# Slot assignment of the squared-activation scratch tiles in the RMS-norm statistics shared by the mixer, FFN and final norms

A Trainium2 kernel in Tile, reviewed for correctness before it was run.

## The reference

~~~python
import jax, jax.numpy as jnp
from jax import lax
import numpy as np
D_MODEL = 1024
BATCH = 1
SEQ = 1024
DEPTH = 2
N_MIXERS = 2
HG_HEADS = 8
HG_DK = D_MODEL // HG_HEADS
HG_DV = D_MODEL // HG_HEADS
HG_KDIM = HG_HEADS * HG_DK
HG_VDIM = HG_HEADS * HG_DV
HG_CHUNK = 64
N_HGRN = (DEPTH + 1) // 2
LRU_WIDTH = D_MODEL
LRU_BLOCKS = 4
LRU_BW = LRU_WIDTH // LRU_BLOCKS
CONV_WIDTH = 4
LRU_C = 8.0
N_LRU = DEPTH // 2
D_FF = ((8 * D_MODEL // 3 + 255) // 256) * 256
EPS = 1e-6
kernel_name = "hgrn2_rglru_interleaved_trunk"
def rmsnorm(x, w):
    xf = x.astype(jnp.float32)
    y = xf * lax.rsqrt(jnp.mean(xf * xf, axis=-1, keepdims=True) + EPS) * w.astype(jnp.float32)
    return y.astype(x.dtype)
def hgrn2_mixer(h, w_in, lb, norm_w, w_out):
    B, S, _ = h.shape
    C = HG_CHUNK
    nc = S // C
    proj = h @ w_in
    q, fl, v, g = jnp.split(proj, [HG_KDIM, 2 * HG_KDIM, 2 * HG_KDIM + HG_VDIM], axis=-1)
    q = jax.nn.silu(q.astype(jnp.float32))
    fl = fl.astype(jnp.float32)
    lbv = lb.astype(jnp.float32)
    log_f = jnp.logaddexp(jnp.log(lbv), jnp.log1p(-lbv) + jax.nn.log_sigmoid(fl))
    k = (1.0 - lbv) * jax.nn.sigmoid(-fl)
    def to_chunks(t, d):
        return t.reshape(B, nc, C, HG_HEADS, d).transpose(1, 0, 3, 2, 4)
    qc = to_chunks(q, HG_DK)
    kc = to_chunks(k, HG_DK)
    vc = to_chunks(v.astype(jnp.float32), HG_DV)
    bc = jnp.cumsum(to_chunks(log_f, HG_DK), axis=3)
    causal = jnp.tril(jnp.ones((C, C), dtype=bool))[:, :, None]
    def step(state, inp):
        qb, kb, vb, bb = inp
        rel = bb[:, :, :, None, :] - bb[:, :, None, :, :]
        decay = jnp.exp(jnp.where(causal, rel, -jnp.inf))
        scores = jnp.einsum('bhtk,bhtsk,bhsk->bhts', qb, decay, kb)
        o = jnp.einsum('bhts,bhsv->bhtv', scores, vb) + jnp.einsum('bhtk,bhkv->bhtv', qb * jnp.exp(bb), state)
        b_last = bb[:, :, -1, :]
        state = jnp.exp(b_last)[..., None] * state + jnp.einsum(
            'bhsk,bhsv->bhkv', kb * jnp.exp(b_last[:, :, None, :] - bb), vb)
        return state, o
    s0 = jnp.zeros((B, HG_HEADS, HG_DK, HG_DV), jnp.float32)
    _, oc = lax.scan(step, s0, (qc, kc, vc, bc))
    o = oc.transpose(1, 0, 3, 2, 4).reshape(B, S, HG_HEADS, HG_DV)
    o = o * lax.rsqrt(jnp.mean(o * o, axis=-1, keepdims=True) + EPS) * norm_w.astype(jnp.float32)
    o = o.reshape(B, S, HG_VDIM) * jax.nn.silu(g.astype(jnp.float32))
    return o.astype(h.dtype) @ w_out
def rglru_mixer(h, w_in, conv_w, conv_b, wa, ba, wx, bx, lam, w_out):
    B, S, _ = h.shape
    proj = h @ w_in
    y, u = jnp.split(proj, [LRU_WIDTH], axis=-1)
    y = jax.nn.gelu(y.astype(jnp.float32))
    u = u.astype(jnp.float32)
    u_pad = jnp.pad(u, ((0, 0), (CONV_WIDTH - 1, 0), (0, 0)))
    cw = conv_w.astype(jnp.float32)
    uc = conv_b.astype(jnp.float32)
    for tap in range(CONV_WIDTH):
        uc = uc + u_pad[:, tap:tap + S, :] * cw[tap]
    ub = uc.reshape(B, S, LRU_BLOCKS, LRU_BW)
    r = jax.nn.sigmoid(jnp.einsum('bsnc,ncd->bsnd', ub, wa.astype(jnp.float32)).reshape(B, S, LRU_WIDTH)
                       + ba.astype(jnp.float32))
    ig = jax.nn.sigmoid(jnp.einsum('bsnc,ncd->bsnd', ub, wx.astype(jnp.float32)).reshape(B, S, LRU_WIDTH)
                        + bx.astype(jnp.float32))
    log_a = -LRU_C * r * jax.nn.softplus(-lam.astype(jnp.float32))
    a = jnp.exp(log_a)
    b_in = jnp.sqrt(-jnp.expm1(2.0 * log_a)) * (ig * uc)
    def combine(left, right):
        a1, b1 = left
        a2, b2 = right
        return a1 * a2, a2 * b1 + b2
    _, hs = lax.associative_scan(combine, (a, b_in), axis=1)
    return (hs * y).astype(h.dtype) @ w_out
def swiglu(h, w_in, w_out):
    gate, up = jnp.split(h @ w_in, [D_FF], axis=-1)
    return (jax.nn.silu(gate) * up) @ w_out
def setup_inputs(seed: int = 0) -> dict:
    key = jax.random.key(seed)
    ks = jax.random.split(key, 24)
    f32 = jnp.float32
    D = D_MODEL
    def nrm(k, shape, fan_in):
        return jax.random.normal(k, shape, f32) * (fan_in ** -0.5)
    x = jax.random.normal(ks[0], (BATCH, SEQ, D), f32)
    norm_mix = 1.0 + 0.02 * jax.random.normal(ks[1], (DEPTH, D), f32)
    norm_ffn = 1.0 + 0.02 * jax.random.normal(ks[2], (DEPTH, D), f32)
    norm_final = 1.0 + 0.02 * jax.random.normal(ks[3], (D,), f32)
    hgrn_w_in = nrm(ks[4], (N_HGRN, D, 2 * HG_KDIM + 2 * HG_VDIM), D)
    hgrn_lb = 0.1 * jax.random.normal(ks[5], (N_HGRN + 1, HG_KDIM), f32)
    hgrn_norm = 1.0 + 0.02 * jax.random.normal(ks[6], (N_HGRN, HG_DV), f32)
    hgrn_w_out = nrm(ks[7], (N_HGRN, HG_VDIM, D), HG_VDIM)
    lru_w_in = nrm(ks[8], (N_LRU, D, 2 * LRU_WIDTH), D)
    lru_conv_w = nrm(ks[9], (N_LRU, CONV_WIDTH, LRU_WIDTH), CONV_WIDTH)
    lru_conv_b = 0.01 * jax.random.normal(ks[10], (N_LRU, LRU_WIDTH), f32)
    lru_wa = nrm(ks[11], (N_LRU, LRU_BLOCKS, LRU_BW, LRU_BW), LRU_BW)
    lru_ba = 0.01 * jax.random.normal(ks[12], (N_LRU, LRU_WIDTH), f32)
    lru_wx = nrm(ks[13], (N_LRU, LRU_BLOCKS, LRU_BW, LRU_BW), LRU_BW)
    lru_bx = 0.01 * jax.random.normal(ks[14], (N_LRU, LRU_WIDTH), f32)
    a0 = jax.random.uniform(ks[15], (N_LRU, LRU_WIDTH), f32, 0.9, 0.999)
    s = a0 ** (1.0 / LRU_C)
    lru_lambda = jnp.log(s) - jnp.log1p(-s)
    lru_w_out = nrm(ks[16], (N_LRU, LRU_WIDTH, D), LRU_WIDTH)
    ffn_w_in = nrm(ks[17], (DEPTH, D, 2 * D_FF), D)
    ffn_w_out = nrm(ks[18], (DEPTH, D_FF, D), D_FF)
    return {"x": x, "norm_mix": norm_mix, "norm_ffn": norm_ffn, "norm_final": norm_final,
            "hgrn_w_in": hgrn_w_in, "hgrn_lb": hgrn_lb, "hgrn_norm": hgrn_norm, "hgrn_w_out": hgrn_w_out,
            "lru_w_in": lru_w_in, "lru_conv_w": lru_conv_w, "lru_conv_b": lru_conv_b,
            "lru_wa": lru_wa, "lru_ba": lru_ba, "lru_wx": lru_wx, "lru_bx": lru_bx,
            "lru_lambda": lru_lambda, "lru_w_out": lru_w_out,
            "ffn_w_in": ffn_w_in, "ffn_w_out": ffn_w_out}
def reference(x, norm_mix, norm_ffn, norm_final, hgrn_w_in, hgrn_lb, hgrn_norm, hgrn_w_out,
              lru_w_in, lru_conv_w, lru_conv_b, lru_wa, lru_ba, lru_wx, lru_bx, lru_lambda, lru_w_out,
              ffn_w_in, ffn_w_out):
    lb_all = jnp.cumsum(jax.nn.softmax(hgrn_lb.astype(jnp.float32), axis=0), axis=0)
    for l in range(DEPTH):
        j = l // N_MIXERS
        hn = rmsnorm(x, norm_mix[l])
        if l % N_MIXERS == 0:
            mix = hgrn2_mixer(hn, hgrn_w_in[j], lb_all[j], hgrn_norm[j], hgrn_w_out[j])
        else:
            mix = rglru_mixer(hn, lru_w_in[j], lru_conv_w[j], lru_conv_b[j], lru_wa[j], lru_ba[j],
                              lru_wx[j], lru_bx[j], lru_lambda[j], lru_w_out[j])
        x = x + mix
        x = x + swiglu(rmsnorm(x, norm_ffn[l]), ffn_w_in[l], ffn_w_out[l])
    return rmsnorm(x, norm_final)
_drawn_inputs = setup_inputs
def setup_inputs(seed=0):
    import zlib
    import numpy as np
    out = dict(_drawn_inputs(seed))
    spreads = {}
    factors = {'norm_ffn': 2.933,
     'norm_final': 27.164,
     'hgrn_lb': 6.736,
     'hgrn_norm': 4.136,
     'lru_ba': 200.0,
     'lru_bx': 64.0,
     'lru_conv_b': 8.0,
     'lru_wa': 3.044}
    for name, (base, spread) in spreads.items():
        noise = np.random.default_rng([zlib.crc32(name.encode()), seed]).standard_normal(out[name].shape)
        drawn = base * np.exp(spread * noise) if base else spread * noise
        out[name] = __import__('jax').numpy.asarray(drawn.astype(out[name].dtype))
    for name, factor in factors.items():
        out[name] = (out[name] * factor).astype(out[name].dtype)
    return out
~~~

## The kernel before

This version deadlocked:

~~~text
DeadlockException: Deadlock detected!
Tile hi_s1_0_1_6414 (needed by I-6416, InstActivation from kernel.py::61) is waiting for a slot of tag 'whi' of pool 'work' (bufs=6); all of that tag's slots are held by hi_a22_0_0_6347, hi_s1_0_0_6310, hi_s2_0_0_6292, hi_s2_0_1_6396, hi_s3_0_0_6327, hi_s4_0_0_6366.
Tile sq_n11_6_6124 (needed by I-6125, InstActivation from kernel.py::61) is waiting for a slot of tag 'A' of pool 'work' (bufs=2); all of that tag's slots are held by c11_0_0_6058, c11_0_1_6116.
Tile raw_fg0_3_6634 (needed by I-6635, InstDMACopy from kernel.py::61) is waiting for a slot of tag 'raw' of pool 'work' (bufs=3); all of that tag's slots are held by raw_fg0_2_6490, raw_fu0_1_6386, raw_fu0_2_6530.
Tile s3_0_2_6534 (needed by I-6537, InstTensorTensor from kernel.py::711) is waiting for a slot of tag 'F' of pool 'work' (bufs=1); all of that tag's slots are held by s3_0_1_6390.
If the tiles on a line above must be live at the same time, raise bufs= for their tag or give some of them another tag.
  line 948, in kernel: with _tile.TileContext(nc) as tc:
~~~

Parts that the change does not touch are left out, as marked.

~~~python
from contextlib import ExitStack
import concourse.bass as bass
import concourse.tile as tile
from concourse import mybir
from concourse.masks import make_identity
from concourse._compat import with_exitstack
F32 = mybir.dt.float32
F32R = mybir.dt.float32r
I32 = mybir.dt.int32
U8 = mybir.dt.uint8
AF = mybir.ActivationFunctionType
ALU = mybir.AluOpType
P = 128
H = 512
EPS = 1e-6
GELU_C = 0.7978845608028654
N_SQ, N_BC, N_OUT = 1400.0, 3000.0, 1500.0
G_LV, G_PK, G_PU, G_PO, LAG = 1300.0, 1000.0, 1500.0, 5500.0, 1000.0
@with_exitstack
def tile_trunk(
    ctx: ExitStack,
    tc: tile.TileContext,
    x: bass.AP,
    norm_mix: bass.AP,
    norm_ffn: bass.AP,
    norm_final: bass.AP,
    hgrn_w_in: bass.AP,
    hgrn_lb: bass.AP,
    hgrn_norm: bass.AP,
    hgrn_w_out: bass.AP,
    lru_w_in: bass.AP,
    lru_conv_w: bass.AP,
    lru_conv_b: bass.AP,
    lru_wa: bass.AP,
    lru_ba: bass.AP,
    lru_wx: bass.AP,
    lru_bx: bass.AP,
    lru_lambda: bass.AP,
    lru_w_out: bass.AP,
    ffn_w_in: bass.AP,
    ffn_w_out: bass.AP,
    out: bass.AP,
    stop: int = 99,
):
    nc = tc.nc
    _, S, D = x.shape
    KT = D // P
    NHALF = S // H
    CPH = H // P
    DFF = ffn_w_out.shape[1]
    NH = hgrn_w_in.shape[2] // (4 * P)
    NB = lru_wa.shape[1]
    cp = ctx.enter_context(tc.tile_pool(name="const", bufs=1))
    sp = ctx.enter_context(tc.tile_pool(name="work", bufs=2))
    ps = ctx.enter_context(tc.tile_pool(name="psum", bufs=8, space=bass.MemoryType.PSUM))
    dp = ctx.enter_context(tc.tile_pool(name="spill", bufs=1, space=bass.MemoryType.DRAM))
    keep = tc.keep_in_program_order
    fix = [True]
    def ordered(f):
        def g(*args, **kwargs):
            ins = f(*args, **kwargs)
            return keep(ins) if fix[0] else ins
        return g
    tt = ordered(nc.vector.tensor_tensor)
    ts = ordered(nc.vector.tensor_scalar)
    stt = ordered(nc.vector.scalar_tensor_tensor)
    vcopy = ordered(nc.vector.tensor_copy)
    act = ordered(nc.scalar.activation)
    dma = ordered(nc.sync.dma_start)
    mm = nc.tensor.matmul
    BUFS = {"slab": 57, "raw": 3, "whi": 6, "wlo": 6, "F": 1}
    def t2k(tag, name, dtype=F32):
        return sp.tile([P, H], dtype, tag=tag, name=name, bufs=BUFS.get(tag, 2))
    def slab(name, dtype=F32):
        return t2k("slab", name, dtype)
    def psb(name):
        return ps.tile([P, H], F32, tag="p", name=name, bufs=8)
    def pe(ins):
        return keep(ins)
    ident = cp.tile([P, P], F32, name="ident")
    make_identity(nc, ident[:])
    ones = cp.tile([P, P], F32, name="ones")
    nc.vector.memset(ones[:], 1.0)
    identi = cp.tile([P, P], U8, name="identi")
    nc.vector.tensor_copy(identi[:], ident[:])
    masks = {}
    for m in (1, 2, 4, 8, 16, 32):
        mf = t2k("D", f"mf{m}")[:, :P]
        nc.gpsimd.memset(mf, 0.0)
        v = mf.rearrange("p (b h m) -> p b h m", h=2, m=m)[:, :, 1, :]
        nc.gpsimd.memset(v, 1.0)
        nb = P // (2 * m)
        nc.gpsimd.affine_select(
            out=v, in_=v, pattern=[[-2 * m, nb], [0, m]], compare_op=ALU.is_ge, fill=0.0, base=0, channel_multiplier=1
        )
        nc.gpsimd.affine_select(
            out=v, in_=v, pattern=[[2 * m, nb], [0, m]], compare_op=ALU.is_ge, fill=0.0, base=m - 1, channel_multiplier=-1
        )
        mi = cp.tile([P, P], U8, name=f"mask{m}")
        nc.gpsimd.tensor_copy(mi[:], mf)
        masks[m] = mi
    xT = [cp.tile([P, S], F32, name=f"xT{d}") for d in range(KT)]
    def half_of(d, half):
        return xT[d][:, half * H : (half + 1) * H]
    ss0 = [cp.tile([P, CPH, 2], F32, name=f"ss0_{half}") for half in range(NHALF)]
    xr = {}
    def load_x(half):
        for j in range(D // H):
            for i in range(CPH):
                t0 = half * H + i * P
                xr[half, i, j] = slab(f"xr{half}_{i}_{j}")
                dma(xr[half, i, j][:], x[0, t0 : t0 + P, j * H : (j + 1) * H])
    def turn_x(half, ds, copy):
        for d in ds:
            pt = psb(f"ptx{half}_{d}")
            dj = (d * P) % H
            for i in range(CPH):
                pe(nc.tensor.transpose(pt[:, i * P : (i + 1) * P], xr[half, i, d * P // H][:, dj : dj + P], ident[:]))
            copy(half_of(d, half), pt[:])
    def square_x(half, i, j):
        junk = t2k("A", f"junk{half}_{i}_{j}")
        act(junk[:], xr[half, i, j][:], AF.Square, accum_out=ss0[half][:, i, j : j + 1])
    def factors_x(half):
        st = sp.tile([P, CPH], F32, tag="st0", name=f"st0_{half}")
        tt(st[:], ss0[half][:, :, 0], ss0[half][:, :, 1], ALU.add)
        return rsqrt(f"n0{half}", st[:], 1.0 / D, CPH)
    def split(name, src, tag="slab", lo_engine=None):
        hi = t2k({"slab": "slab", "w": "whi"}[tag], f"hi_{name}", F32R)
        lo = t2k({"slab": "slab", "w": "wlo"}[tag], f"lo_{name}", F32R)
        act(hi[:], src, AF.Copy)
        (lo_engine.tensor_tensor if lo_engine else tt)(lo[:], src, hi[:], ALU.subtract)
        return hi, lo
    def load(name, src, shape):
        raw = sp.tile(shape, F32, tag="raw", name=f"raw_{name}", bufs=BUFS["raw"])
        dma(raw[:], src)
        return raw
    def w_cols(name, w, c0, tag="w", lo_engine=None):
        raw = load(name, w[:, c0 : c0 + P].rearrange("(k p) f -> p k f", p=P), [P, KT, P])
        res = []
        for j in range(KT // 4):
            hi, lo = split(f"{name}_{j}", raw[:, 4 * j : 4 * j + 4, :].rearrange("p k f -> p (k f)"), tag, lo_engine)
            res += [(hi[:, k * P : (k + 1) * P], lo[:, k * P : (k + 1) * P]) for k in range(4)]
        return res
    def w_row(name, w, r, lo_engine=None, tag="w"):
        raw = load(name, w[r : r + P, :], [P, D])
        res = []
        for j in range(D // H):
            hi, lo = split(f"{name}_{j}", raw[:, j * H : (j + 1) * H], tag, lo_engine)
            res += [(hi[:, k * P : (k + 1) * P], lo[:, k * P : (k + 1) * P]) for k in range(4)]
        return res
    clock = [0.0]
    jobs, cores = [], []
    def step(c):
        try:
            c[1] = clock[0] + next(c[0])
        except StopIteration:
            (cores if c in cores else jobs).remove(c)
    def tick(ns):
        clock[0] += ns
        for c in jobs[:]:
            if c[1] <= clock[0]:
                step(c)
        for c in cores[:2]:
            if c[1] <= clock[0] and (c is cores[0] or cores[0][2]["tail"]):
                step(c)
    def start(gen):
        c = [gen, clock[0]]
        jobs.append(c)
        return c
    def finish(c):
        while c in jobs:
            step(c)
    def gemm(pt, ops, first=True, last=True, skip=False, ns=648):
        n = len(ops)
        for i, ((wh, wl), (xh, xl)) in enumerate(ops):
            st = (first and i == 0, last and i == n - 1)
            pe(mm(pt, wh, xh, start=st[0], stop=False, skip_group_check=skip))
            pe(mm(pt, wh, xl, start=False, stop=False, skip_group_check=skip))
            pe(mm(pt, wl, xh, start=False, stop=st[1], skip_group_check=skip))
            tick(ns)
    def rsqrt(name, src, scale, n):
        m = sp.tile([P, n], F32, tag="rs_m", name=f"rm_{name}")
        ts(m[:], src, scale, EPS, ALU.mult, ALU.add)
        yi = sp.tile([P, n], I32, tag="rs_i", name=f"ri_{name}")
        ts(yi[:], m[:].bitcast(I32), -0.5, 1597463007.0, ALU.mult, ALU.add)
        y = yi[:].bitcast(F32)
        for it in range(3):
            a = sp.tile([P, n], F32, tag="rs_a", name=f"ra_{name}_{it}")
            yn = sp.tile([P, n], F32, tag="rs_y", name=f"ry_{name}_{it}")
            tt(a[:], y, y, ALU.mult)
            stt(a[:], a[:], -0.5, m[:], ALU.mult, ALU.mult)
            stt(yn[:], a[:], 1.5, y, ALU.add, ALU.mult)
            y = yn[:]
        return y
    def norm_stats(name, half):
        st = psb(f"st_{name}")
        for d in range(KT):
            sq = t2k("A", f"sq_{name}_{d}")
            act(sq[:], half_of(d, half), AF.Square)
            yield N_SQ
            for i in range(CPH):
                first = d == 0 and i == 0
                pe(
                    mm(
                        st[:, i : i + 1],
                        sq[:, i * P : (i + 1) * P],
                        ones[:, 0:1],
                        start=first,
                        stop=d == KT - 1,
                        skip_group_check=True,
                    )
                )
        return rsqrt(name, st[:, :CPH], 1.0 / D, CPH)
    def row_scale(name, rs):
        dg = sp.tile([P, CPH, P], F32, tag="slab", name=f"dg_{name}", bufs=BUFS["slab"])
        tt(
            dg[:],
            ident[:].unsqueeze(1).to_broadcast([P, CPH, P]),
            rs.unsqueeze(2).to_broadcast([P, CPH, P]),
            ALU.mult,
        )
        yield N_BC
        bc = psb(f"bc_{name}")
        for i in range(CPH):
            pe(mm(bc[:, i * P : (i + 1) * P], ones[:], dg[:, i, :], start=True, stop=True))
        return bc
    hn = {}
    def norm_half(name, wname, wi, half, rs=None):
        nm = f"{name}{half}"
        if rs is None:
            rs = yield from norm_stats(nm, half)
        bc = yield from row_scale(nm, rs)
        hn[half] = []
        for d in range(KT):
            h = slab(f"hf_{nm}_{d}")
            stt(h[:], half_of(d, half), pc(wname, wi * KT + d), bc[:], ALU.mult, ALU.mult)
            hi, lo = split(f"hn_{nm}_{d}", h[:], lo_engine=nc.gpsimd if d % 2 else None)
            hn[half].append((hi[:], lo[:]))
            yield 0.0
    sops = {}
    def norm_strassen(name, wname, wi, half):
        nm = f"{name}{half}"
        rs = yield from norm_stats(nm, half)
        bc = yield from row_scale(nm, rs)
        K2 = KT // 2
        def normed(d):
            h = slab(f"hs_{nm}_{d}")
            stt(h[:], half_of(d, half), pc(wname, wi * KT + d), bc[:], ALU.mult, ALU.mult)
            return h
        if half == 0:
            sops["f"] = []
            for d in range(KT):
                h = normed(d)
                sops["f"].append(h)
                key = "11" if d < K2 else "21"
                sops.setdefault(key, []).append(split(f"b_{nm}_{d}", h[:], lo_engine=nc.gpsimd if d % 2 else None))
            return
        b11, b21 = sops["f"][:K2], sops["f"][K2:]
        b12, b22, t3 = [], [], []
        sops["t2"] = []
        for j in range(K2):
            b12.append(normed(j))
            b22.append(normed(K2 + j))
            t = slab(f"t3_{nm}_{j}")
            tt(t[:], b22[j][:], b12[j][:], ALU.subtract)
            t3.append(t)
            t = slab(f"t2_{nm}_{j}")
            tt(t[:], t3[j][:], b11[j][:], ALU.add)
            sops["t2"].append(split(f"t2_{nm}_{j}", t[:], lo_engine=nc.gpsimd))
            tt(b11[j][:], b12[j][:], b11[j][:], ALU.subtract)
            tt(b21[j][:], t[:], b21[j][:], ALU.subtract)
        for k, v in (("t1", b11), ("t3", t3), ("t4", b21), ("22", b22)):
            sops[k] = [
                split(f"{k}_{nm}_{j}", v[j][:], lo_engine=nc.gpsimd if j % 3 == 1 else None) for j in range(K2)
            ]
    def hn_ops(ws, half):
        return list(zip(ws, hn[half]))
    def add_x(d, half, po):
        xs = half_of(d, half)
        tt(xs, xs, po[:], ALU.add)
    def lower_bounds():
        lbm, lb0, lb1, omlb = small("lbm"), small("lb0"), small("lb1"), small("omlb")
        tt(lbm[:], pcs("lb", 0, KT), pcs("lb", KT, KT), ALU.max)
        tt(lb0[:], pcs("lb", 0, KT), lbm[:], ALU.subtract)
        tt(lb1[:], pcs("lb", KT, KT), lbm[:], ALU.subtract)
        act(lb0[:], lb0[:], AF.Exp)
        act(lb1[:], lb1[:], AF.Exp)
        tt(lb0[:], lb0[:], lb1[:], ALU.add)
        nc.vector.reciprocal(lb0[:], lb0[:])
        tt(omlb[:], lb1[:], lb0[:], ALU.mult)
        return omlb
    def hgrn(norms, after):
        w_in, w_out = hgrn_w_in[0], hgrn_w_out[0]
        KD = NH * P
        omlb = lower_bounds()
        ats = [sp.tile([P, CPH, P], F32, tag="slab", name=f"at{i}", bufs=BUFS["slab"]) for i in range(2)]
        for a in ats:
            nc.gpsimd.memset(a[:], 0.0)
        n_at = [0]
        state = {}
        def core(h, half, hd, qt, ft, kt, gt, vt, sink, flags):
            nm = f"{h}_{half}"
            ct = lambda a, c: a[:, c * P : (c + 1) * P]
            at = ats[n_at[0] % 2]
            n_at[0] += 1
            lv = psb(f"lv0_{nm}")
            for c in range(CPH):
                pe(mm(ct(lv, c), ct(kt, c), ct(qt, c), start=True, stop=True))
            nc.vector.copy_predicated(
                at[:], identi[:].unsqueeze(1).to_broadcast([P, CPH, P]), lv[:].rearrange("p (c t) -> p c t", t=P)
            )
            qp = t2k("D", f"qp_{nm}")
            tt(qp[:], qt[:], ft[:], ALU.mult)
            yield G_LV
            Tt = t2k("F", f"T_{nm}")
            T, off, m = ft[:], 0, 1
            while m < P:
                lv = psb(f"lv{m}_{nm}")
                if m < 64:
                    for c in range(CPH):
                        pe(mm(ct(lv, c), ct(kt, c), ct(qp, c), start=True, stop=True))
                    sel = lambda a: a.rearrange("p c (b h m) -> p c b h m", h=2, m=m)[:, :, :, 1, :]
                    msk = masks[m][:].rearrange("p (b h m) -> p b h m", h=2, m=m)[:, :, 1, :]
                    msk = msk.unsqueeze(1).to_broadcast([P, CPH, P // (2 * m), m])
                else:
                    for c in range(CPH):
                        pe(
                            mm(
                                lv[0:64, c * 64 : (c + 1) * 64],
                                kt[:, c * P : c * P + 64],
                                qp[:, c * P + 64 : (c + 1) * P],
                                start=True,
                                stop=True,
                            )
                        )
                n2 = H // (2 * m)
                Tv = T.rearrange("p (n h) -> p n h", h=2)
                qv = qp[:].rearrange("p (n h m) -> p n h m", h=2, m=m)[:, :, 1, :]
                kv = kt[:].rearrange("p (n h m) -> p n h m", h=2, m=m)[:, :, 0, :]
                tt(kv, kv, Tv[:, :, 1:2].to_broadcast([P, n2, m]), ALU.mult)
                tt(qv, qv, Tv[:, :, 0:1].to_broadcast([P, n2, m]), ALU.mult)
                Tn = Tt[:, off : off + n2]
                off += n2
                tt(Tn, Tv[:, :, 0], Tv[:, :, 1], ALU.mult)
                if m < 64:
                    nc.vector.copy_predicated(sel(at[:]), msk, sel(lv[:].rearrange("p (c t) -> p c t", t=P)))
                else:
                    nc.scalar.copy(at[0:64, :, 64:P], lv[0:64, : CPH * 64].rearrange("p (c t) -> p c t", t=64))
                T, m = Tn, 2 * m
                yield G_LV
            pk = psb(f"pk_{nm}")
            for c in range(CPH):
                pe(nc.tensor.transpose(ct(pk, c), ct(kt, c), ident[:]))
            kT = slab(f"kT_{nm}")
            act(kT[:], pk[:], AF.Copy)
            yield G_PK
            pu = psb(f"pu_{nm}")
            vs = lambda c: vt[c // 2][:, (c % 2) * 2 * P + hd * P : (c % 2) * 2 * P + (hd + 1) * P]
            Ss = [state.get(h)]
            St = slab(f"S_{nm}")
            for c in range(CPH):
                pe(mm(ct(pu, c), ct(kT, c), vs(c), start=True, stop=True))
            for c in range(CPH):
                if half == NHALF - 1 and c == CPH - 1:
                    continue
                S1 = ct(St, c)
                if Ss[-1] is None:
                    nc.vector.tensor_copy(S1, ct(pu, c))
                else:
                    stt(S1, Ss[-1], T[:, c : c + 1], ct(pu, c), ALU.mult, ALU.add)
                Ss.append(S1)
            state[h] = Ss[-1]
            yield G_PU
            po = psb(f"po_{nm}")
            for c in range(CPH):
                pe(mm(ct(po, c), at[:, c, :], vs(c), start=True, stop=Ss[c] is None))
                if Ss[c] is not None:
                    pe(mm(ct(po, c), ct(qp, c), Ss[c], start=False, stop=True))
            sq = t2k("A", f"osq_{nm}")
            act(sq[:], po[:], AF.Square)
            ss = sp.tile([P, CPH], F32, tag="ss", name=f"ss_{nm}")
            nc.vector.tensor_reduce(
                ss[:], sq[:].rearrange("p (c v) -> p c v", v=P), mybir.AxisListType.X, ALU.add
            )
            rs = rsqrt(f"o{nm}", ss[:], 1.0 / P, CPH)
            on = slab(f"on_{nm}")
            tt(
                on[:].rearrange("p (c v) -> p c v", v=P),
                po[:].rearrange("p (c v) -> p c v", v=P),
                rs.unsqueeze(2).to_broadcast([P, CPH, P]),
                ALU.mult,
            )
            flags["tail"] = True
            yield G_PO
            pt = psb(f"pt_{nm}")
            for c in range(CPH):
                pe(nc.tensor.transpose(ct(pt, c), ct(on, c), ident[:]))
            og = t2k("B", f"og_{nm}")
            stt(og[:], pt[:], pc("hn", 0), gt[:], ALU.mult, ALU.mult)
            sink[half] = split(f"o{nm}", og[:])
        def silu_from(o, name, pt):
            sg = t2k("A", f"sg_{name}")
            act(sg[:], pt[:], AF.Sigmoid)
            tt(o[:], sg[:], pt[:], ALU.mult)
# ... lines 405 to 426 left out
        def values_start(wv, side):
# ... lines 428 to 438 left out
            for c2 in range(CPH // 2):
                vt.append(slab(f"vt_0_0_{c2}"))
                act(vt[-1][:], pvs[c2][:], AF.Copy)
            return vt
        def values(hp, half, wv):
            vt = []
            for c2 in range(CPH // 2):
# ... lines 446 to 450 left out
                if c2 == 0 and hp:
                    drain_tail(1 - half)
                vt.append(slab(f"vt_{hp}_{half}_{c2}"))
                act(vt[-1][:], pv[:], AF.Copy)
            return vt
        def unit(h, half, hd, ws, vt, sink):
# ... lines 457 to 460 left out
            drain_tail(1)
            kt = slab(f"k_{nm}")
            ft = t2k("E", f"f_{nm}")
            act(kt[:], pf[:], AF.Sigmoid, scale=-1.0)
            ts(kt[:], kt[:], omlb[:, h : h + 1], None, ALU.mult)
            ts(ft[:], kt[:], -1.0, 1.0, ALU.mult, ALU.add)
            pq = psb(f"pq_{nm}")
            gemm(pq[:], hn_ops(wq, half))
            qt = silu_from(t2k("B", f"q_{nm}"), f"q{nm}", pq)
            pg = psb(f"pg_{nm}")
            gemm(pg[:], hn_ops(wg, half))
            drain(1)
            gt = silu_from(slab(f"g_{nm}"), f"g{nm}", pg)
            flags = {"tail": False}
            cores.append([core(h, half, hd, qt, ft, kt, gt, vt, sink, flags), clock[0] + LAG, flags])
# ... lines 476 to 486 left out
        for h in range(NH):
# ... lines 488 to 496 left out
            ws = [
                w_cols(f"{n}{h}", w_in, c0 + h * P, "slab" if h == 0 and c0 != KD else "w")
                for n, c0 in (("f", KD), ("q", 0), ("g", 3 * KD))
            ]
# ... lines 501 to 540 left out
    def lru(norms, after):
        w_in, w_out = lru_w_in[0], lru_w_out[0]
        TB = lru_wa.shape[2] // P
        W = NB * TB * P
        tails, carry = {}, {}
        nhz, ncz = decay_rates()
        def conv_half(n, half, ws):
            res = []
            for i in range(TB):
# ... lines 550 to 552 left out
                gemm(pu[:], hn_ops(ws[i], half))
                uc = slab(f"uc_{nm}")
                ts(uc[:], pu[:], pc("cw", 3 * KT + c), pc("cb", c), ALU.mult, ALU.add)
                for s in (1, 2, 3):
# ... lines 557 to 560 left out
                if half + 1 < NHALF:
                    tails[c] = sp.tile([P, 3], F32, tag="tail", name=f"tail_{nm}")
# ... lines 563 to 569 left out
        def gelu2(c, half, wy):
            nm = f"{c}_{half}"
            py = psb(f"py_{nm}")
            gemm(py[:], hn_ops(wy, half))
            y2 = slab(f"y2_{nm}")
            act(y2[:], py[:], AF.Square)
            ts(y2[:], y2[:], 0.044715, 1.0, ALU.mult, ALU.add)
# ... lines 577 to 580 left out
        def recur(n, ucs, y2s):
# ... lines 582 to 586 left out
            for half in range(NHALF):
                gates, ths = [], []
                for i in range(TB):
                    c = n * TB + i
                    nm = f"{c}_{half}"
                    for gi, bname in enumerate(("ba", "bx")):
# ... lines 593 to 599 left out
                        )
                        g = t2k("E" if gi else "B", f"gt{gi}_{nm}")
                        keep(act(g[:], pg[:], AF.Sigmoid, bias=pc(bname, c)))
                        gates.append(g)
                for i in range(TB):
                    c = n * TB + i
                    ths.append(t2k("D", f"th_{c}_{half}"))
                    keep(act(ths[i][:], gates[2 * i][:], AF.Tanh, scale=nhz[:, c : c + 1]))
                for i in range(TB):
# ... lines 609 to 614 left out
                for i in range(TB):
# ... lines 616 to 621 left out
                    tt(th[:], th[:], ig[:], ALU.mult)
                    hs = t2k("A", f"hs_{nm}")
                    nc.vector.tensor_tensor_scan(
                        hs[:], r[:], th[:], carry[c][:] if half else 0.0, ALU.mult, ALU.add
                    )
                    if half + 1 < NHALF:
                        carry[c] = sp.tile([P, 1], F32, tag="carry", name=f"carry_{nm}")
# ... lines 629 to 643 left out
        for n in range(NB):
# ... lines 645 to 667 left out
            if n == NB - 1:
                wl = project_w(n, "slab")
            my = recur(n, ucs, y2s)
            if n < NB - 1:
# ... lines 672 to 678 left out
    def ffn(l, norms, after):
        w_in, w_out = ffn_w_in[l], ffn_w_out[l]
        NF = DFF // P
        K2 = KT // 2
        hd = [dp.tile([P, S], F32, name=f"hd{l}_{f}") for f in range(NF)]
# ... lines 684 to 690 left out
        def begin(f):
# ... lines 692 to 695 left out
            product(pb, f"a12_{nm}", flat(rg, 1), "21")
            c11 = t2k("A", f"c11_{nm}")
            act(c11[:], pa[:], AF.Copy)
            tt(c11[:], c11[:], pb[:], ALU.add)
            act(c11[:], c11[:], AF.Silu)
            return rg, pa, c11
        def rest(f, rg, pa, c11):
# ... lines 703 to 706 left out
            a11, a12, a21, a22 = flat(rg, 0), flat(rg, 1), flat(ru, 0), flat(ru, 1)
            s1, s2, s3 = t2k("D", f"s1_{nm}"), t2k("E", f"s2_{nm}"), t2k("F", f"s3_{nm}")
            add(s1[:], a21, a22, ALU.add)
            add(s2[:], s1[:], a11, ALU.subtract)
            add(s3[:], a11, a21, ALU.subtract)
            pc_, pd = psb(f"pc_{nm}"), psb(f"pd_{nm}")
            product(pa, f"s2_{nm}", s2[:], "t2", False)
            u2 = t2k("B", f"u2_{nm}")
            act(u2[:], pa[:], AF.Copy)
            product(pc_, f"s1_{nm}", s1[:], "t1")
            add(s2[:], a12, s2[:], ALU.subtract)
            product(pa, f"s3_{nm}", s3[:], "t3", False)
            u3 = t2k("u", f"u3_{nm}")
            act(u3[:], pa[:], AF.Copy)
            c22 = t2k("u", f"c22_{nm}")
            tt(c22[:], u3[:], pc_[:], ALU.add)
            product(pd, f"a22_{nm}", a22, "t4")
# ... lines 724 to 731 left out
        NJ, DG = NF // 2, KT // 2
        sub, plus = ALU.subtract, ALU.add
        ht = {}
        def h_tile(f, half):
            ht[f, half] = slab(f"ht{l}_{f}_{half}")
            keep(nc.sync.dma_start(ht[f, half][:], hd[f][:, half * H : (half + 1) * H]))
            return ht[f, half][:]
        def w_part(name, f, cols=None):
            if cols is None:
                raw = sp.tile([P, D], F32, tag="raw", name=f"raw_{name}", bufs=BUFS["raw"])
            else:
                raw = slab(f"raw_{name}")
            src = w_out[f * P : (f + 1) * P, :]
            keep(nc.sync.dma_start(raw[:], src if cols is None else src[:, cols * H : (cols + 1) * H]))
# ... lines 746 to 764 left out
        def items(r, j, ld):
# ... lines 766 to 771 left out
            a11, a21 = ld[0][:, :H], ld[0][:, H:]
            s1, s2 = t2k("D", f"ds1{nm}"), t2k("E", f"ds2{nm}")
            if r == 1:
                a22 = ld[1][:]
                b11, b21, b12, b22 = ht[top, 1][:], ht[bot, 1][:], ld[2], ld[3]
                keep(add(s1[:], a21, a22, plus))
                keep(add(s2[:], s1[:], a11, sub))
                t2 = t2k("A", f"dt2{nm}")
                tt(b11, b12, b11, sub)
                tt(t2[:], b22, b11, sub)
# ... lines 782 to 838 left out
    def final_half(half):
# ... lines 840 to 842 left out
        for i in range(CPH):
            t0 = half * H + i * P
            ot = sp.tile([P, D], F32, tag="raw", name=f"ot{half}_{i}", bufs=BUFS["raw"])
# ... lines 846 to 879 left out
    ]
    rows = t2k("F", "rows")[:, :P]
    nrows = sum(v.shape[0] for _, v in vecs)
    col = {}
# ... lines 884 to 896 left out
    prm = cp.tile([P, P], F32, name="prm")
# ... lines 898 to 902 left out
    def small(name, n=KT):
        return cp.tile([P, n], F32, name=name)
# ... lines 905 to 926 left out
_INS = [
# ... lines 928 to 931 left out
_OUTS = [((1, 1024, 1024), "float32")]
def kernel(**inputs):
# ... lines 934 to 940 left out
    for name in _INS:
        a = _np.ascontiguousarray(inputs[name])
        arrays[f"in_{name}_dram"] = a
        args.append(nc.dram_tensor(f"in_{name}_dram", a.shape, _mybir.dt.from_np(a.dtype), kind="ExternalInput").ap())
    for i, (shape, dtype) in enumerate(_OUTS):
        dt = _mybir.dt.from_np(_np.dtype(dtype))
        args.append(nc.dram_tensor(f"out_{i}_dram", shape, dt, kind="ExternalOutput").ap())
# ... lines 948 to 952 left out
~~~

## The change

The norm statistics square each 128-row slice of the residual stream on ScalarE and reduce it over partitions with a matmul against `ones`. The squared slices now come from the large `slab` tag instead of the two-slot tag `A`. This lets the second half's statistics run while two FFN column blocks have already been begun and keep their `c11` tiles in `A`. The arithmetic and the SBUF footprint stay as they were.

~~~diff
--- before.py
+++ after.py
@@ -194,9 +194,9 @@
         return y
     def norm_stats(name, half):
         st = psb(f"st_{name}")
         for d in range(KT):
-            sq = t2k("A", f"sq_{name}_{d}")
+            sq = slab(f"sq_{name}_{d}")
             act(sq[:], half_of(d, half), AF.Square)
             yield N_SQ
             for i in range(CPH):
                 first = d == 0 and i == 0
~~~

## The check

The check is the build for the chip, then a run in the instruction-level simulator with its race detector on. The run must end, and the outputs must be finite and agree with the reference within bounds. The ways it can end:

A. it passes
B. a data race: two accesses to the same memory (SBUF, PSUM or DRAM) that nothing orders, a PSUM bank conflict among them
C. a semaphore race: a wait that different increments can meet, or an increment or clear that is not ordered with a wait and can change what the wait sees
D. deadlock or hang: instructions wait on each other for ever, whether the build finds the cycle, the simulator stops, or the run times out
E. NaN or inf turns up in an output or on the way
F. wrong values: finite, but they differ from the reference by more than the check allows
G. a read of memory that was never written or still holds another tile's data, or an access out of bounds
H. the build refuses the kernel: no space, an operand or instruction that the hardware rules do not allow, or a check of the builder such as low-precision accumulation
I. the chip stops the program with an error

## The review, before the run

**The old cycle.** The report gives trace numbers: `c11_0_0` 6058, `c11_0_1` 6116, `sq_n11_6` 6124. Tag `A` has two slots. Both `c11` tiles live from `begin(0)` and `begin(1)` until `rest(0)` and `rest(1)`. `rest` needs operands `t2`, `t1`, `t3`, `t4` and `22`, which `norm_strassen` builds only after `norm_stats` for half 1 ends. So `sq_n11_6` was a third live tile of `A`, and the tiles ahead of it depended on it.

The other three lines follow from this. The `whi` slots hold weights for products PE cannot reach. `s3_0_2` waits behind `s3_0_1`, whose split needs `whi`. `raw_fg0_3` waits behind three `raw` tiles whose readers in `rest` are blocked.

**Criterion.** Slots of a tag are granted in code order. If the live tiles of every tag fit at each point of the trace, the earliest unissued instruction can always proceed. Relaxed ACT and DVE order does not change that.

**Tag `A` after the change.** At 6124 it holds two `c11` tiles and nothing else asks. The numbers then show `rest(0)`, `rest(1)`, `begin(2)` (`raw_fg0_2` 6490), `rest(2)` (`raw_fu0_2` 6530), `begin(3)`, so no third `c11` is live. A new `A` tile in the unseen end of `rest` would break this. The visible part uses `B`, `u`, `D`, `E` and `F`.

**Tag `slab`, 57 slots; the place that deserves the least trust.** Within one generator an `sq` is written, held over `yield N_SQ`, read by four matmuls and then dead. That adds one live slab per running norm.
- FFN peak: seven operand sets of four hi/lo pairs make 56. At the last split of `22` the count is 16 + 8 + 24 + 6 + 1 raw + 2 = 57, exactly full. Every `sq` precedes `row_scale` and all `normed` calls, so none is live there.
- At `sq_n11_*`: eight `f` tiles plus 16 for `11` and `21` make 24, plus HGRN leftovers. There is room.
- At `n10` and the FFN 1 norm: the mixer's 32 `hn` tiles should be past their last gemm, since the final output projection follows the units. The same norm soon takes 24 slabs itself.
- At `n20` and the final norm's first half: the down projection keeps `ht` tiles and some raw columns in slabs. Its body is mostly hidden, so one extra slab cannot be proved to fit. The later `n2` norms need 16 per half, which suggests slack.

**Other tags.** `raw`: `fg0_0`, `fg0_1` and `fu0_0` fill the three slots, and the next load comes after `rest(0)` has freed two. `F`: one `s3` at a time. In HGRN a second core advances only after `tail`, when `T` is dead. PSUM: `pa` of two blocks, `pb` and `st` make four of eight banks during `begin(1)`, and `rest(0)` with the second `pa` also needs four.

**Ordering.** The ACT write, the PE read and slot reuse of `sq` are tracked through tile accesses. No manual semaphore is involved, and the DRAM spill is untouched.

**Shape and dtype.** `slab(name)` calls the same `t2k`, giving `[P, H]` F32. `sq[:, i * P : (i + 1) * P]` stays valid. The tile is fully written before it is read.

**Space.** No tag is added or enlarged. `A` remains in use for `c11`, `osq`, `hs` and `dt2`.

**PSUM accumulation.** In `st`, only the first matmul has `start`. The other columns find clear written-bits and overwrite, which is an idiom the Trainium skill, "PSUM — Partial Sum Buffer", allows for disjoint columns. This is unchanged.

**Numerics.** The same values go through the same instructions.

The remaining doubt is a later deadlock hidden behind this one, in the down projection or layer 1.

A 74%, B 2%, C 1%, D 15%, E 1%, F 4%, G 1%, H 2%, I 0%.

Forecast: A

## The result

The version passed the check.

## Why

**The cycle that is gone.** By trace number, the code order is `c11_0_0` 6058, `c11_0_1` 6116, then `sq_n11_6` 6124. The square is last, so it is the waiter. The two `c11` tiles fill tag `A`, which `BUFS.get(tag, 2)` gives two slots.

A `c11` tile is passed to `rest`, whose code follows 6124. In `rest`, `product(pa, f"s2_{nm}", s2[:], "t2", False)` takes operands that `norm_strassen` builds for half 1 only after `norm_stats` has returned. So the square waited for the `c11` tiles, they waited for `rest`, and `rest` waited for the statistics that needed the square. The use of `c11` inside `rest` lies in lines left out; the report's list of holders fits it.

The other three lines of the report come later in code, from 6414 on, and are the backlog. `hi_s1_0_1` 6414 waits behind six `whi` holders, 6292 to 6396, whose products PE could not finish. `s3_0_2` 6534 waits behind `s3_0_1` 6390, and `raw_fg0_3` 6634 behind three earlier `raw` tiles.

The report also shows that ACT was not held to program order there. `hi_s2_0_0` 6292, an ACT write, had its slot while I-6125, also ACT, was stuck. So `fix[0]` was presumably off.

**What the change does.** `sq = slab(f"sq_{name}_{d}")` asks for a slot of the 57-slot tag. The earlier version deadlocked and this one passed with that line as the only difference, so the two runs decide the cause.

**Why `slab` has room at that point.** During the half-1 squares, the FFN holds eight `f` tiles and 16 hi/lo tiles for `11` and `21`, 24 in all, plus leftovers. A square is read by four matmuls after `yield N_SQ` and is then dead. The visible product in `begin` reads `21`, built in half 0, so nothing visible ahead of those matmuls on PE needs half 1.

**Why the full point is not touched.** At the last split of `22` the tag holds 16 + 8 + 24 + 6 tiles, one raw tile, and its hi and lo: 57. Every square of that norm is dead by then, because `rs = yield from norm_stats(nm, half)` precedes every `normed` call.

With 56 slots, the last lo would wait for a slot. The only tile about to die is the raw one that this same subtraction reads, and the other holders are operands kept for the blocks still to come. That would be a new deadlock (not run).

**Ordering and values.** `slab` and `t2k("A", ...)` both give `[P, H]` F32. ACT writes the whole tile, PE reads it, and tile tracking orders its reuse. In `st` every matmul is given `start=first`, and `first` is true only for the first one. The others write columns whose bits that start cleared, so the first slice overwrites and later slices add.

**Not settled.** Most of the down projection, the start of `begin` and the start and end of `rest` are left out, so their slab margin is known only from the pass. Three slots for `A` might also have broken the cycle (not run). Whether the squares in `slab` cost or save time is not shown.

## On a chip

The pass says nothing of run time, and it leaves open how close the chip's own activation results come to the simulator's. The Trainium skill, "ScalarE: Activation LUTs", says each function is a table of piecewise cubics with its own error budget, and this kernel uses Sigmoid, Tanh, Exp and Silu. No chip run is shown.

## The review in hindsight

The forecast was right. The step that decided it was placing 6058, 6116 and 6124 in order, then noting that `rest` needs `t2`, which exists only after the half-1 statistics. That made the `A` line the cause and the other three its backlog, so one moved tile could clear all four.

The second useful step was the count of 57 at the last `22` split, together with the remark that every square precedes the `normed` calls. Without it, a tag that runs exactly full would have been a fair reason to expect a second deadlock. The 15% left for D matched what the left-out down projection kept unproved.

One flaw is real but small. The review says "`A` remains in use for `c11`, `osq`, `hs` and `dt2`". That list omits `junk` in `square_x` and `sg` in `silu_from`, both visible as `t2k("A", ...)`. A full slot argument for `A` would have to show that the HGRN's `osq` and `sg` tiles are dead before two `c11` tiles are held. The report already shows it: both slots of `A` were held by `c11` tiles, so every earlier tile of that tag had given up its slot.

## What to carry to other kernels

When a deadlock report lists several tags, sort every waiter and holder by trace number and start from the earliest waiter; here the later lines were only backlog. A short-lived scratch tile should not share a small tag with tiles that stay live until work depending on that scratch is done. When such a tile is moved to a bigger tag, recount that tag at its fullest point and check that the moved tile is dead there.
